# A change to a kernel

A Trainium2 kernel in Tile. Each change is traced through the code before it is run; then its result is given, and at the end why.

## The inputs

From the reference program:

~~~python
D_MODEL = 2048
BATCH = 1
SEQ = 128
DEPTH = 1
DEC_BATCH = 1
DEC_SEQ = 256
PAST_LEN = 128
GRID_W = 64
WA = 512
WB = 512
N_POOL_GROUPS = 4
POOL_GC = WB // N_POOL_GROUPS
POOL_WINDOWS = (2, 4, 8, 16)
WC = 1024
N_HEADS = 4
HEAD_DIM = WC // N_HEADS
CONV_A_WIDTH = 31
FFN_CONV_WIDTH = 3
D_FF = 5632
CHUNK = 64
N_BRANCH = 3
N_MOD = 6
EPS = 1e-6
FORGET_BIAS = 3.0
OFF_GLU = 0
OFF_POOL = OFF_GLU + 2 * WA
OFF_QKV = OFF_POOL + WB
OFF_OG = OFF_QKV + 3 * WC
OFF_GATES = OFF_OG + WC
OFF_MERGE = OFF_GATES + 4 * N_HEADS
N_IN = OFF_MERGE + N_BRANCH * D_MODEL
kernel_name = 'hybrid_diffusion_conv_pool_mlstm_step'
~~~

The reference program's inputs, by name, type and shape:

~~~text
x_prompt: float32 [1, 128, 2048]
x_sample: float32 [1, 256, 2048]
state_C: float32 [1, 1, 2, 4, 256, 256]
state_n: float32 [1, 1, 2, 4, 256]
state_m: float32 [1, 1, 2, 4]
c: float32 [1, 2048]
c_ctx: float32 [2048]
w_ada: float32 [1, 2048, 12288]
b_ada: float32 [1, 12288]
norm_mix_pre: float32 [1, 2048]
norm_mix_post: float32 [1, 2048]
norm_ffn_pre: float32 [1, 2048]
norm_ffn_post: float32 [1, 2048]
w_in: float32 [1, 2048, 11792]
b_in: float32 [1, 11792]
conv_a_w: float32 [1, 31, 512]
conv_a_b: float32 [1, 512]
ln_a_w: float32 [1, 512]
ln_a_b: float32 [1, 512]
w_a_out: float32 [1, 512, 2048]
w_pool: float32 [1, 4, 128, 512]
pool_scale: float32 [1, 2048]
mlstm_norm_w: float32 [1, 1024]
w_c_out: float32 [1, 1024, 2048]
w_out: float32 [1, 2048, 2048]
w_ffn_up: float32 [1, 2048, 11264]
ffn_conv_w: float32 [1, 3, 5632]
ffn_conv_b: float32 [1, 5632]
w_ffn_down: float32 [1, 5632, 2048]
~~~

## The kernel

This version passes the check below. Parts that the changes do not touch are left out, as marked.

~~~python
from collections import deque
from contextlib import ExitStack
import ml_dtypes
import numpy as np
import concourse.bacc as bacc
import concourse.bass as bass
import concourse.tile as tile
from concourse import bass_utils, mybir
from concourse._compat import with_exitstack
F32 = mybir.dt.float32
F32R = mybir.dt.float32r
BF16 = mybir.dt.bfloat16
AF = mybir.ActivationFunctionType
ALU = mybir.AluOpType
PSUM = bass.MemoryType.PSUM
P = 128
D = 2048
KD = D // P
SEQ = 128
LAT = 256
NT = SEQ + LAT
HW = NT + 2
GRID_W = 64
ROWS = LAT // GRID_W
WA = 512
WC = 1024
NH = 4
HD = WC // NH
TAPS = 31
HALF = TAPS // 2
DFF = 5632
NF = DFF // P
EPS = 1e-6
NEG = -1.0e30
PIECE = 1024
CBUF = HALF + (SEQ + HALF) + ROWS * (GRID_W + HALF)
# ... lines 37 to 43 stand in the diff
    ("norm_mix_post", KD),
    ("norm_ffn_pre", KD),
    ("norm_ffn_post", KD),
    ("b_in", 93),
    ("conv_a_w", 4 * TAPS),
    ("conv_a_b", 4),
    ("ln_a_w", 4),
    ("ln_a_b", 4),
    ("pool_scale", KD),
    ("mlstm_norm_w", 8),
    ("ffn_conv_w", 3 * NF),
    ("ffn_conv_b", NF),
    ("pool_edge", 26),
# ... lines 57 to 63 left out
T_GLU, T_POOL, T_Q, T_K, T_V, T_OG, T_GATE, T_MERGE = 0, 8, 12, 20, 28, 36, 44, 45
class Piece:
    def __init__(self, src, shape, use, after=None, before=None, vec=None, early=False, onload=None,
                 whole=False):
        self.src = src
        self.shape = shape
        self.use = use
        self.after = after or []
        self.before = before
        self.vec = vec
        self.early = early
        self.onload = onload
        self.whole = whole
@with_exitstack
def body(ctx: ExitStack, tc: tile.TileContext, i, o):
    nc = tc.nc
    ctx.enter_context(tc.manual_schedule())
    act, dve, pe, sync, gp = nc.scalar, nc.vector, nc.tensor, nc.sync, nc.gpsimd
    def open_pool(name, side):
        cm = tc.tile_pool(name=name, bufs=1, side=side, reuse_waits="tile")
# ... lines 84 to 86 left out
    cp = ctx.enter_context(tc.tile_pool(name="const", bufs=1, side="left"))
    wp = ctx.enter_context(tc.tile_pool(name="wp", bufs=1, side="left"))
    hp = ctx.enter_context(tc.tile_pool(name="hp", bufs=1, side="left"))
    psp = ctx.enter_context(tc.tile_pool(name="psp", bufs=1, space=PSUM))
    uid = [0]
    def name(base):
        uid[0] += 1
        return f"{base}{uid[0]}"
    def bank(b, shape=(P, 512)):
        return psp.tile(list(shape), F32, name=name("ps"), tag=f"bank{b}")
    rot = {"acc": 3, "bg": 0}
    def accbank():
        rot["acc"] = (rot["acc"] + 1) % 4
        return bank(rot["acc"])
    def bgbank():
        rot["bg"] = (rot["bg"] + 1) % 4
        return bank(4 + rot["bg"])
    def tmp(tag="t", n=NT, bufs=4, dt=F32):
        return cp.tile([P, n], dt, name=name(tag), tag=tag, bufs=bufs)
    vec = cp.tile([P, NV], F32, name="vec")
    condT = cp.tile([P, KD, 2], F32, name="condT")
    ident = cp.tile([P, P], F32, name="ident")
    identb = cp.tile([P, P], BF16, name="identb")
    pair = cp.tile([4, 2], F32, name="pair")
    ones = cp.tile([P, P], F32, name="ones")
    eps = cp.tile([P, 1], F32, name="eps")
    S1 = cp.tile([P, KD, 2], F32, name="S1")
    H1 = cp.tile([P, KD, 2], F32, name="H1")
    MODR = cp.tile([P, 4, KD, 2, 2], F32, name="MODR")
# ... lines 116 to 122 stand in the diff
    dve.memset(eps, EPS)
    def v(n, c=0, w=1):
        return vec[:, VOFF[n] + c : VOFF[n] + c + w]
    def vb(n, c, w):
        return v(n, c, w).unsqueeze(2).broadcast_to([P, w, 2])
    def split(hi, lo, src):
        act.activation(hi, src, AF.Copy)
        dve.tensor_sub(lo, src, hi.bitcast(F32))
    class Pair:
        def __init__(self, pool, shape, tag, bufs=1):
            self.hi = pool.tile(shape, F32R, name=name(tag + "h"), tag=tag + "h", bufs=bufs)
            self.lo = pool.tile(shape, F32R, name=name(tag + "l"), tag=tag + "l", bufs=bufs)
    def mm3(out, wh, wl, x, xl, first, last):
        pe.matmul(out, wh, x, start=first, stop=False, skip_group_check=True)
        pe.matmul(out, wh, xl, start=False, stop=False, skip_group_check=True)
        pe.matmul(out, wl, x, start=False, stop=last, skip_group_check=True)
    NRAW, NHI, NLO, AHEAD = 4, 3, 3, 2
    ERAW, EHI, EAHEAD = 6, 4, 3
    stream = []
    bgq = [deque(), deque(), deque()]
    def run_stream():
        n = len(stream)
        raws, his, vraws = {}, {}, {}
        free = {True: ERAW, False: NRAW}
        def load(j):
            pc = stream[j]
            if pc.early:
                t = app.tile([P, PIECE], F32, name=name("eraw"), tag="eraw", bufs=ERAW)
            else:
                t = wp.tile([P, PIECE], F32, name=name("raw"), tag="raw", bufs=NRAW)
            f = int(np.prod(pc.shape))
            dst = t[:, :f]
            if len(pc.shape) > 1:
                dst = dst.rearrange("p (a b) -> p a b", a=pc.shape[0])
            if pc.onload is not None:
                pc.onload()
            sync.dma_start(dst, pc.src)
            raws[j] = (t, f)
            free[pc.early] -= 1
        def dosplit(j):
            pc = stream[j]
            t, f = raws.pop(j)
            if pc.whole:
                src = t[:, :f]
                if len(pc.shape) > 1:
                    src = src.rearrange("p (a b) -> p a b", a=pc.shape[0])
                his[j] = (src, None)
                return
            free[pc.early] += 1
# ... lines 172 to 174 left out
            if pc.early:
                hi = app.tile([P, PIECE], F32R, name=name("ehi"), tag="ehi", bufs=EHI)
                lo = app.tile([P, PIECE], F32R, name=name("elo"), tag="elo", bufs=EHI)
            else:
                hi = wp.tile([P, PIECE], F32R, name=name("whi"), tag="whi", bufs=NHI)
                lo = wp.tile([P, PIECE], F32R, name=name("wlo"), tag="wlo", bufs=NLO)
# ... lines 181 to 189 left out
        mmj = [j for j in range(n) if stream[j].vec is None]
        state = {"ld": 0, "sp": 0}
        def load_ahead():
            while state["ld"] < n and free[stream[state["ld"]].early]:
                load(state["ld"])
                state["ld"] += 1
        def split_to(j):
            while state["sp"] < min(j, n):
                dosplit(state["sp"])
                state["sp"] += 1
# ... lines 200 to 202 left out
        for q, j in enumerate(mmj):
            pc = stream[j]
# ... lines 205 to 211 left out
            pc.use(*his.pop(j))
            if pc.whole:
                free[pc.early] += 1
# ... lines 215 to 217 left out
            pend = list(pc.after)
            for b in bgq:
                if b:
                    b.popleft()()
            if len(bgq[2]) > 2:
                bgq[2].popleft()()
# ... lines 224 to 227 left out
    def flush_bg(which=(0, 1, 2)):
        for w in which:
            while bgq[w]:
                bgq[w].popleft()()
# ... lines 232 to 235 left out
    gp.dma_start(ident, i["ident"])
    gp.dma_start(identb, i["identb"])
    gp.dma_start(pair, i["pair"])
    def sqrt_table():
        act.activation(tmp("dm", 1, bufs=1), eps, AF.Sqrt)
# ... lines 241 to 244 left out
    gp.memset(cs4.bitcast(F32), 0.0)
    dve.tensor_mul(cs, condT, sg)
    act.activation(cs4[:, :, 0:2], cs, AF.Copy)
    dve.tensor_sub(cs4[:, :, 2:4], cs, cs4[:, :, 0:2].bitcast(F32))
    R = {}
    def token_sums(ps, ss, first, last):
        for t in range(3):
            pe.matmul(ps[:, 384 + t : 385 + t], ss[:, t * P : (t + 1) * P], ones[:, 0:1], start=first and t == 0,
                      stop=last, skip_group_check=True)
    def token_scale(ps, key):
        c = tmp("rc", 3, bufs=1)
        act.activation(c, ps[:, 384:387], AF.Sqrt, bias=eps, scale=1.0 / D)
        dve.reciprocal(c, c)
        for t in range(3):
            pe.matmul(ps[:, t * P : (t + 1) * P], c[:, t : t + 1].broadcast_to([P, P]), ident, start=t == 0, stop=True,
                      skip_group_check=True)
        r = cp.tile([P, NT], F32, name=name("r"), tag="rscale")
        act.activation(r, ps[:, :NT], AF.Copy)
        R[key] = r
    def rms_scale(ss, key, ps):
        token_sums(ps, ss, True, True)
        token_scale(ps, key)
    def sumsq_tile(ss, src, first):
        if first:
            act.activation(ss, src, AF.Square)
        else:
            t = tmp()
            act.activation(t, src, AF.Square)
            dve.tensor_add(ss, ss, t)
    def rms1_part(k):
        def f():
            if k == 0:
                R["ss1"] = cp.tile([P, NT], F32, name="ss1", tag="ss")
            sumsq_tile(R["ss1"], x1[:, k], k == 0)
        return f
    def rms1_end():
        ps = bank(7)
        pe.matmul(ps[:, :NT], ones, R["ss1"], start=True, stop=True)
        t = tmp()
        act.activation(t, ps[:, :NT], AF.Sqrt, bias=eps, scale=1.0 / D)
# ... lines 285 to 290 stand in the diff
            st["t"] = tmp()
            dve.tensor_mul(st["t"], x1[:, k], R["r1"])
        def p2():
# ... lines 294 to 300 stand in the diff
        def p3():
            dve.tensor_sub(hx[k].lo, st["t"], hx[k].hi.bitcast(F32))
        return p1, p2, p3
    ada = {}
    def ada_use(g, q):
        def f(hi, lo):
            if q == 0:
                ada[g] = bank(4 + g % 2)
            ps = ada[g]
            for a in range(2):
                k = 2 * q + a
                if lo is None:
                    pe.matmul(ps[0:2], cs[:, k], hi[:, a], start=False, stop=k == KD - 1, skip_group_check=True)
                    continue
                pe.matmul(ps, cs4[:, k], hi[:, a], start=k == 0, stop=False, skip_group_check=True)
                pe.matmul(ps, cs4[:, k], lo[:, a], start=False, stop=k == KD - 1, skip_group_check=True)
        return f
    def ada_rows(g):
        def f():
            row = app.tile([4, 512], F32, name=name("row"), tag="row", bufs=2)
            act.activation(row, ada[g][0:4, :], AF.Copy)
            if g < 7:
                bgq[1].append(lambda: None)
            bgq[1].append(lambda: ada_cols(g, row))
        return f
    def ada_cols(g, row):
        ps = bank(6)
        for c in range(4):
            pe.matmul(ps[:, 2 * c : 2 * c + 2], row[:, c * P : (c + 1) * P], pair, start=True, stop=True,
                      skip_group_check=True)
        bgq[1].append(lambda: ada_mod(g, ps))
    def ada_mod(g, ps):
        k = 2 * g
        pv = ps[:, 0:8].rearrange("p (k c) -> p k c", c=2)
        dve.scalar_tensor_tensor(S1[:, k : k + 2], pv[:, 0:2], 1.0, vb("b_ada", KD + k, 2), ALU.add, ALU.add)
        dve.tensor_mul(S1[:, k : k + 2], S1[:, k : k + 2], vb("norm_mix_pre", k, 2))
        dve.tensor_add(H1[:, k : k + 2], pv[:, 2:4], vb("b_ada", k, 2))
# ... lines 338 to 343 left out
        if g < 7:
            bgq[1].extend((a1, both(a2, b1), both(b2, a3), b3))
        else:
            a1()
            b1()
            bgq[1].extend((both(a2, b2), both(a3, b3)))
    bgq[0].append(lambda: None)
    for k in range(0, KD, 3):
        bgq[0].append(lambda k=k: [rms1_part(c)() for c in range(k, min(k + 3, KD))])
    bgq[0].append(rms1_end)
    acc = {}
    EARLY = (T_GATE, T_GLU + 4, T_GLU, T_GLU + 5)
    def early_use(g):
        def f(hi, lo):
            for c, t in enumerate(EARLY):
                if g == 0:
                    acc["z", t] = bank(c)
                w = slice(c * P, (c + 1) * P)
                for a in range(2):
                    k = 2 * g + a
                    mm3(acc["z", t][:, :NT], hi[:, a, w], lo[:, a, w], hx[k].hi, hx[k].lo, k == 0, k == KD - 1)
        return f
    def early_piece(g, **kw):
        return Piece(i["w_in0"][g], (2, 512), early_use(g), **kw)
    def part_use(t, b, k0, k1):
        def f(hi, lo):
            if k0 == 0:
                acc["z", t] = bank(b)
            ps = acc["z", t][:, :NT]
            for k in range(k0, k1):
                mm3(ps, hi[:, k - k0], lo[:, k - k0], hx[k].hi, hx[k].lo, k == 0, k == KD - 1)
        return f
    def part_piece(t, b, k0, k1, **kw):
        return Piece(i["w_in"][t, :, k0:k1], (k1 - k0, P), part_use(t, b, k0, k1), **kw)
    TX, TY = T_GLU + 1, T_GLU + 6
    for g in range(8):
        for q in range(8):
            stream.append(Piece(i["w_ada1"][g, :, 2 * q : 2 * q + 2], (2, 512), ada_use(g, q), early=True,
                                whole=g < 2 and q % 2 == 1,
                                after=[ada_rows(g)] if q == 7 else None,
                                onload=(lambda c=q // 2: load_x(c)) if g == 0 and q % 2 else None))
            if q == 2 and g > 1:
                stream.append(early_piece(g - 2))
# ... lines 387 to 410 left out
    def dense_use(key, part, nparts, x=None):
        def f(hi, lo):
            src = x if x is not None else hx
# ... lines 414 to 421 left out
    def dense(key, src, after, before=None, x=None):
        for part in range(2):
            stream.append(Piece(src[:, 8 * part : 8 * part + 8], (8, P), dense_use(key, part, 2, x),
                                after=after if part == 1 else None, before=before if part == 0 else None))
    def zt(t, after, before=None):
# ... lines 427 to 434 left out
    def rowt(n, tag, bufs=1, p=36):
# ... lines 436 to 445 left out
        act.activation(e, e, AF.Exp, scale=-1.0)
# ... lines 447 to 525 left out
        ps = bgbank()
# ... lines 527 to 531 left out
        ps = bgbank()
# ... lines 533 to 546 left out
    def za_after(c):
        def f():
            b = cv("cbuf", CBUF)
            gp.memset(b, 0.0)
            ps, s, bias = acc[("z", T_GLU + c)], glu["s", c], v("b_in", T_GLU + c)
# ... lines 552 to 562 left out
    def conv_part(c, q):
        def f():
            b = glu["b", c]
            if q == 0:
                glu["acc"] = Z["p"].tile([P, CPOS], F32, name=name("cacc"), tag="cacc")
# ... lines 568 to 624 left out
    def pool_after(g):
        def f():
# ... lines 627 to 636 left out
            def ctx_sum():
                cur = b0
                step = 1
                off = 0
# ... lines 641 to 660 left out
            def row(tl, r, m=1):
# ... lines 662 to 689 left out
    HDS = {}
# ... lines 691 to 720 left out
    def v_use(h, part):
        def f(hi, lo):
# ... lines 723 to 725 left out
            outs = (b0[:, 0:HD], b0[:, HD : 2 * HD], b1[:, 0:HD])
            for a in range(4):
                k = 4 * part + a
                for t in range(3):
                    xh, xl = hx[k].hi[:, t * P : (t + 1) * P], hx[k].lo[:, t * P : (t + 1) * P]
# ... lines 731 to 745 left out
    def head_parts(h):
        W = {}
# ... lines 748 to 752 left out
        def s1():
# ... lines 754 to 756 left out
            for d in range(2):
                ps = bank(4 + d)
                r = 32 * d + h
                pe.matmul(ps, ident[0:36, r : r + 1].broadcast_to([36, P]), Z["NM"], start=True, stop=False,
                          skip_group_check=True)
# ... lines 762 to 770 left out
            for c in range(2):
                pe.matmul(psy[:, 0:SEQ], k[c][:, 0:SEQ], q[c][:, 0:SEQ], start=c == 0, stop=c == 1,
                          skip_group_check=True)
            for c in range(2):
                pe.matmul(psy[:, SEQ + c * P : SEQ + (c + 1) * P], k[c][:, 0:SEQ], ident, start=False, stop=True,
                          skip_group_check=True)
            W["sx"], W["sy"] = psx, psy
        def s2():
            for d in range(2):
                D = zp.tile([P, 512], F32, name=name("D"), tag="DA" if d == 0 else "DB")
                full, part = half[d]
# ... lines 782 to 784 left out
        def s3():
            for d in range(2):
                D = W["D", d]
                full, part = half[d]
                off = LAT * (full - 1)
                dve.tensor_mul(D[:, 0:LAT], D[:, 0:LAT], W["sx"][:, off : off + LAT])
                off = LAT * (part - 1) + P * (part - 1)
# ... lines 792 to 798 left out
        def unit_pe(n):
            d, t = units[n]
            D, vt = W["D", d], HDS["v", h]
            full, part = half[d]
# ... lines 803 to 819 left out
        def unit_post(n):
# ... lines 821 to 827 left out
            dn = tmp("dn", 1, bufs=2)
# ... lines 829 to 854 left out
        def s11():
            ss = W["ss"]
# ... lines 857 to 881 left out
    stream.append(early_piece(7, before=early_end, after=[open_z, gates_after, zb_after(0), za_after(0), zb_after(1)]))
    stream.append(part_piece(TX, 7, 14, 16, after=[za_after(1)]))
    stream.append(part_piece(TY, 4, 14, 16, after=[zb_after(2)]))
# ... lines 885 to 887 left out
    for h in range(NH):
        for part in range(4):
            stream.append(Piece(i["w_v"][h, :, 4 * part : 4 * part + 4], (4, HD), v_use(h, part),
                                before=v_before(h) if part == 0 else None,
                                after=[v_after(h)] if part == 3 else None))
# ... lines 893 to 909 left out
        conditions(lambda n: pool.tile([P, PIECE], F32, name=name("cb"), tag=f"cb{n}"))
    def conditions(alloc):
        MX["junk"], MX["silu"] = alloc(4), 0
        MX["cb"] = [[alloc(2 * c + h) for h in range(2)] for c in range(2)]
        def part(c, h):
# ... lines 915 to 917 left out
                dve.tensor_mul(t, t, MX["junk"])
# ... lines 919 to 921 left out
        for c in range(2):
            for h in range(2):
                part(c, h)
    def gate_after(n, b):
        def f():
            t = T_MERGE + 16 * b + n
            s = tmp("sig", bufs=3)
            act.activation(s, acc[("z", t)][:, :NT], AF.Sigmoid, bias=v("b_in", t))
            MX["s", b] = s
        return f
    def ab_use(n):
        def f(hi, lo):
            ps, ps2 = bgbank(), bgbank()
            MX["a"], MX["b"] = ps, ps2
            x = Z["ya"]
            for k in range(4):
                mm3(ps[:, :NT], hi[:, k], lo[:, k], x.hi[:, k], x.lo[:, k], k == 0, k == 3)
            g = n // 4
            x = Z["pl"]
            mm3(ps2[:, :NT], hi[:, 4], lo[:, 4], x.hi[:, g], x.lo[:, g], True, True)
        return f
    def ab_after(n):
        def f():
            m = MX["p"].tile([P, NT], F32, name=name("mix"), tag=f"mix{n}")
            dve.tensor_mul(m, MX["s", 0], MX["a"][:, :NT])
            t = tmp()
            dve.scalar_tensor_tensor(t, MX["b"][:, :NT], v("pool_scale", n), MX["s", 1], ALU.mult, ALU.mult)
# ... lines 949 to 951 left out
    def c_use(n):
        def f(hi, lo):
            ps = bgbank()
            MX["c"] = ps
            x = Z["hc"]
            for k in range(8):
                mm3(ps[:, :NT], hi[:, k], lo[:, k], x.hi[:, k], x.lo[:, k], k == 0, k == 7)
        return f
    def c_after(n):
        def f():
            t = tmp()
# ... lines 963 to 965 left out
    def ada2(m, n, half):
        def f(raw):
            assert MX["silu"] == 4
            for c in range(2):
                dve.scalar_tensor_tensor(MX["junk"], raw, 1.0, MX["cb"][c][half], ALU.mult, ALU.mult,
                                         accum_out=MODR[:, m, n, c, half : half + 1])
        return f
    a2 = deque()
    for m in range(3):
        for n in range(KD):
            for half in range(2):
                a2.append(Piece(i["w_ada2"][m, n, :, PIECE * half : PIECE * (half + 1)], (PIECE,), None,
                                vec=ada2(m, n, half)))
    def interleave(k=1):
        for _ in range(k):
            if a2:
                stream.append(a2.popleft())
    for n in range(KD):
# ... lines 984 to 987 left out
        stream.append(Piece(i["w_br"][n, :, 0:5], (5, P), ab_use(n),
                            before={0: open_mx, KD - 1: lambda: split_mixes()}.get(n), after=[ab_after(n)]))
        stream.append(Piece(i["w_br"][n, :, 5:13], (8, P), c_use(n), after=[c_after(n)]))
    mixp = [None] * KD
    X = {}
    def scaled(out, src, G, k):
        act.activation(out[:, :SEQ], src[:, :SEQ], AF.Copy, scale=G[:, k, 0:1])
        act.activation(out[:, SEQ:NT], src[:, SEQ:NT], AF.Copy, scale=G[:, k, 1:2])
    def scaled_v(out, src, G, k):
        dve.tensor_scalar_mul(out[:, :SEQ], src[:, :SEQ], G[:, k, 0:1])
        dve.tensor_scalar_mul(out[:, SEQ:NT], src[:, SEQ:NT], G[:, k, 1:2])
    def open_x():
        close_pool(br_cm[0])
        cm, pool = open_pool("xp", "left")
        ctx.push(cm)
        X["x"] = pool.tile([P, KD, NT], F32, name="x2")
        X["p"] = pool
        for c in range(4):
            gp.dma_start(X["x"][:, 4 * c : 4 * c + 4], i["xT"][:, 4 * c : 4 * c + 4])
        for k in range(NMIX0, KD):
            split_mix(k)
# ... lines 1009 to 1015 stand in the diff
    def split_mixes():
        for k in range(NMIX0):
            split_mix(k)
    mo = [None] * KD
    ss2 = cp.tile([P, NT], F32, name="ss2", tag="ss")
    def wo_after(n):
        def f():
            t = MX["p"].tile([P, NT], F32, name=name("mo"), tag=f"mix{n}")
            ps = acc[("wo", n)][:, :NT]
            mo[n] = t
            if n < KD - 1:
                scaled(t, ps, G1, n)
                sumsq_tile(ss2, ps, n == 0)
            else:
                R["sq"] = tmp()
                act.activation(R["sq"], ps, AF.Square)
                scaled(t, ps, G1, n)
            if n == KD - 2:
                sqrt_table()
                bgq[1].append(wo_sums)
                bgq[1].append(lambda: finish_ffn())
        return f
    def wo_sums():
        R["ps2"] = bgbank()
        token_sums(R["ps2"], ss2, True, False)
    for n in range(KD):
        dense(("wo", n), i["w_out"][n], [wo_after(n)], before=open_x if n == 0 else None, x=mixp)
        if n > 1:
            interleave(2)
        if n == KD - 2:
            assert not a2
    assert not a2
    def mod_sum(m):
        t = tmp("ms", 2 * KD, bufs=1).rearrange("p (k c) -> p k c", c=2)
        dve.tensor_add(t, MODR[:, m, :, :, 0], MODR[:, m, :, :, 1])
        return t
    def finish_g1():
        dve.tensor_add(G1, mod_sum(0), vb("b_ada", 2 * KD, KD))
        dve.tensor_mul(G1, G1, vb("norm_mix_post", 0, KD))
    def finish_ffn():
        dve.tensor_add(H2, mod_sum(1), vb("b_ada", 3 * KD, KD))
# ... lines 1057 to 1064 stand in the diff
        dve.tensor_add(out, src, X["x"][:, k])
    ss3 = cp.tile([P, NT], F32, name="ss3", tag="ss")
    HU = {}
    def h2_a(k):
        if k < KD:
            residual(k, mo[k], R["ps2"][:, :NT] if k == 0 else R["r2"], X["x"][:, k])
    def h2_b(k):
        if k < KD:
            x = X["x"][:, k]
# ... lines 1074 to 1080 stand in the diff
            if k == 0:
                act.activation(ss3, x, AF.Square)
            else:
                HU["s", k] = tmp()
                act.activation(HU["s", k], x, AF.Square)
    def h2_c(k):
        if k < KD:
            dve.tensor_sub(hx[k].lo, HU[k], hx[k].hi.bitcast(F32))
            if k:
                dve.tensor_add(ss3, ss3, HU["s", k])
    def h2_step(k):
        h2_a(k + 1)
        h2_b(k)
        h2_c(k)
    def open_f():
        flush_bg()
        token_sums(R["ps2"], R["sq"], False, True)
        token_scale(R["ps2"], "r2")
# ... lines 1099 to 1101 left out
    def close_mx():
        close_pool(mx_cm[0])
        cm, pool = open_pool("fp", "right")
        ctx.push(cm)
        F["p"] = pool
        rms_scale(ss3, "r3", bank((rot["acc"] + 1) % 4))
    fx = [None] * NF
    NUP0 = 6
    def up0_use(k):
        def f(hi, lo):
            for c in range(NUP0):
                if k == 0:
                    acc["up", c] = accbank() if c < 2 else bank(2 + c)
                w = slice(c * P, (c + 1) * P)
                mm3(acc["up", c][:, :HW], hi[:, w], lo[:, w], hx[k].hi, hx[k].lo, k == 0, k == KD - 1)
            h2_step(k + 2)
# ... lines 1118 to 1124 stand in the diff
        def f():
            bgq[2].extend((first, taps, last))
        def first():
            pu, pg = acc[("up", 2 * n)], acc[("up", 2 * n + 1)]
            r = R["r3"]
            hb = tmp("hb", 4, bufs=2)
            act.activation(hb[:, 0:2], pu[:, NT:HW], AF.Copy)
            act.activation(hb[:, 2:4], pg[:, NT:HW], AF.Copy)
            g = tmp()
            dve.tensor_mul(g, pg[:, :NT], r)
            u = tmp()
            dve.tensor_mul(u, pu[:, :NT], r)
            st.update(hb=hb, g=g, u=u)
        def taps():
            g, hb = st["g"], st["hb"]
            act.activation(g[:, :SEQ], g[:, :SEQ], AF.Identity, bias=hb[:, 2:3])
            act.activation(g[:, SEQ:], g[:, SEQ:], AF.Identity, bias=hb[:, 3:4])
            y = tmp()
            w = [v("ffn_conv_w", 3 * n + j) for j in range(3)]
            act.activation(y, g, AF.Identity, bias=v("ffn_conv_b", n), scale=w[1])
            st["y"] = y
            for dst, src, wj in (
                ((1, SEQ), (0, SEQ - 1), w[0]),
                ((0, SEQ - 1), (1, SEQ), w[2]),
                ((SEQ + GRID_W, NT), (SEQ, NT - GRID_W), w[0]),
                ((SEQ, NT - GRID_W), (SEQ + GRID_W, NT), w[2]),
            ):
                a = y[:, dst[0] : dst[1]]
                dve.scalar_tensor_tensor(a, g[:, src[0] : src[1]], wj, a, ALU.mult, ALU.add)
        def last():
            y, u, hb = st["y"], st["u"], st["hb"]
            act.activation(y, y, AF.Gelu_apprx_tanh)
            t = f_tile(n)
            dve.scalar_tensor_tensor(t[:, :SEQ], u[:, :SEQ], hb[:, 0:1], y[:, :SEQ], ALU.add, ALU.mult)
# ... lines 1159 to 1164 stand in the diff
                acc["up", t] = accbank()
            for a in range(8):
                k = 8 * part + a
                mm3(acc["up", t][:, :HW], hi[:, a], lo[:, a], hx[k].hi, hx[k].lo, k == 0, k == KD - 1)
# ... lines 1169 to 1175 stand in the diff
            a3.append(Piece(i["w_ada2"][3, n, :, PIECE * half : PIECE * (half + 1)], (PIECE,), None,
                            vec=ada2(3, n, half)))
    for t in range(NUP0, 2 * NF):
        for part in range(2):
# ... lines 1180 to 1295 stand in the diff
    kk, n = w.shape
    return np.ascontiguousarray(w.reshape(kk // P, P, n // P, P).transpose(2, 1, 0, 3))
def _layout(a):
    f = np.float32
    w_in, b_in = a["w_in"][0], a["b_in"][0]
    og = 2 * WA + 512 + 3 * WC
    ga = og + WC
    mg = ga + 4 * NH
    gw = np.zeros((D, P), f)
    gb = np.zeros((P,), f)
    for src, dst in ((0, 0), (2, 32), (1, 64), (3, 96)):
        gw[:, dst : dst + NH] = w_in[:, ga + src * NH : ga + (src + 1) * NH]
        gb[dst : dst + NH] = b_in[ga + src * NH : ga + (src + 1) * NH]
    w_in_t = _tiles(np.concatenate([w_in[:, :ga], gw, w_in[:, mg:]], axis=1))
    b_in_t = np.concatenate([b_in[:ga], gb, b_in[mg:]])
    early = w_in_t[[T_GATE, T_GLU + 4, T_GLU, T_GLU + 5]]
    w_in0 = np.ascontiguousarray(early.reshape(4, P, 8, 2, P).transpose(2, 1, 3, 0, 4)).reshape(8, P, 2, 512)
    vo = 2 * WA + 512 + 2 * WC
    w_v = np.ascontiguousarray(w_in[:, vo : vo + WC].reshape(KD, P, NH, HD).transpose(2, 1, 0, 3))
    b_v = np.ascontiguousarray(b_in[vo : vo + WC].reshape(NH, HD))
    w_ada = a["w_ada"][0].reshape(D, 6, D)
    pair = np.stack([w_ada[:, 1], w_ada[:, 0]], axis=1).reshape(KD, P, 2, 8, 256)
    w_ada1 = np.ascontiguousarray(pair.transpose(3, 1, 0, 2, 4).reshape(8, P, KD, 512))
    w_ada2 = np.ascontiguousarray(w_ada[:, 2:6].transpose(1, 2, 0)).reshape(4, KD, P, D)
    w_br = np.concatenate(
        [
            _tiles(a["w_a_out"][0]),
            np.stack([a["w_pool"][0][n // 4][:, (n % 4) * P : (n % 4 + 1) * P] for n in range(KD)])[:, :, None, :],
            _tiles(a["w_c_out"][0]),
        ],
        axis=2,
    )
    up = _tiles(a["w_ffn_up"][0])
# ... lines 1329 to 1341 stand in the diff
        "norm_mix_post": _ft(a["norm_mix_post"][0]),
        "norm_ffn_pre": _ft(a["norm_ffn_pre"][0]),
        "norm_ffn_post": _ft(a["norm_ffn_post"][0]),
        "b_in": _ft(b_in_t),
        "conv_a_w": a["conv_a_w"][0].reshape(TAPS, 4, P).transpose(2, 1, 0).reshape(P, -1),
        "conv_a_b": _ft(a["conv_a_b"][0]),
        "ln_a_w": _ft(a["ln_a_w"][0]),
        "ln_a_b": _ft(a["ln_a_b"][0]),
        "pool_scale": _ft(a["pool_scale"][0]),
        "mlstm_norm_w": _ft(a["mlstm_norm_w"][0]),
        "ffn_conv_w": a["ffn_conv_w"][0].reshape(3, NF, P).transpose(2, 1, 0).reshape(P, -1),
        "ffn_conv_b": _ft(a["ffn_conv_b"][0]),
    }
# ... lines 1355 to 1359 left out
    vecs["pool_edge"] = np.broadcast_to(np.array(edge, f), (P, len(edge)))
    vec = np.ascontiguousarray(np.concatenate([vecs[n] for n, _ in VEC_PARTS], axis=1).astype(f, copy=False))
    x = np.concatenate([a["x_prompt"][0], a["x_sample"][0]], axis=0)
    xT = np.ascontiguousarray(x.T.reshape(KD, P, NT).transpose(1, 0, 2))
    cond2 = np.stack([a["c_ctx"], a["c"][0]])
    condT = np.ascontiguousarray(cond2.reshape(2, KD, P).transpose(2, 1, 0))
    cn = np.concatenate([a["state_C"][0, 0], a["state_n"][0, 0][..., None]], axis=-1)
    cn = np.ascontiguousarray(cn.reshape(2, NH, 2, P, HD + 1).transpose(1, 3, 0, 2, 4))
    m0 = np.zeros((36, 1), f)
    m0[0:NH, 0] = a["state_m"][0, 0, 0]
    m0[32 : 32 + NH, 0] = a["state_m"][0, 0, 1]
    s, t = np.arange(P)[:, None], np.arange(P)[None, :]
    fwd = np.where(s <= t, 0.0, NEG)
    bwd = np.where(s >= t, 0.0, NEG)
    mask = np.stack([fwd, bwd], axis=1).astype(ml_dtypes.bfloat16)
    ident = np.eye(P, dtype=f)
    pairm = np.array([[1, 0], [0, 1], [1, 0], [0, 1]], f)
    return {
        "xT": xT, "condT": condT, "cond2": cond2, "vec": vec, "w_ada1": w_ada1, "w_ada2": w_ada2, "w_in": w_in_t,
        "w_v": w_v, "b_v": b_v, "w_br": w_br, "w_out": _tiles(a["w_out"][0]), "w_in0": w_in0, "w_up0": w_up0, "w_up": w_up, "w_down": w_down,
        "cn": cn, "m0": m0, "mask": mask,
        "ident": ident, "identb": ident.astype(ml_dtypes.bfloat16), "pair": pairm,
    }
def kernel(**inputs):
    a = {n: np.asarray(x) for n, x in inputs.items()}
# ... lines 1385 to 1396 stand in the diff
        np.ascontiguousarray(y[:SEQ])[None],
        np.ascontiguousarray(y[SEQ:])[None],
        np.ascontiguousarray(cn[..., :HD])[None, None],
        np.ascontiguousarray(cn[..., HD])[None, None],
        np.ascontiguousarray(np.stack([m[0:NH], m[32 : 32 + NH]]))[None, None],
    )
~~~

## The check

Each version is built for the chip and then run in the instruction-level simulator with its race detector on. The run must end, and the outputs must be finite and agree with the reference within bounds. A version can fail by a data race, a semaphore race, a deadlock, NaN or inf, wrong values, a read of memory that it has not written, or a refusal by the build. The simulator fills memory that was never written with NaN and refuses most reads of bytes that still belong to an earlier tile. Tile gives a tile its slot at its first write; tiles of one tag take their slots in the order in which the code first writes them, while other ready work may be reordered; a deadlock over slots is found when the kernel is built. The race detector takes semaphore waits and drains, with what follows from them, as order. Queue order serves between TensorE's matmuls and transposes, except in the row-tile case below; on another engine it does not order a compute instruction's write after an earlier compute instruction's read, whatever the distance. It also counts as data races, when nothing orders them, two engines on one PSUM bank and 32-partition quadrant, reads included; two matmuls from different row tiles of one tiling mode into one bank and quadrant; and two Pool instructions in which different Q7 cores both read or both write the same 16 partitions, the cores being counted from each operand's start partition. A wait on an engine's compute instruction covers its earlier compute instructions. Most reads of SBUF or PSUM bytes last written under another tensor's name are refused, padding included.

## Change 1, to the kernel above

~~~diff
--- before.py
+++ after.py
@@ -37,7 +37,8 @@
 CPOS = CBUF - 2 * HALF
 CLAT0 = HALF + SEQ + HALF
 CROW = GRID_W + HALF
-GROUPS = (6, 5, 5)
+HALF_D = 1024
+NB = 512
 VEC_PARTS = (
     ("b_ada", 6 * KD),
     ("norm_mix_pre", KD),
@@ -116,7 +117,9 @@
     G1 = cp.tile([P, KD, 2], F32, name="G1")
     S2 = cp.tile([P, KD, 2], F32, name="S2")
     H2 = cp.tile([P, KD, 2], F32, name="H2")
-    G2 = cp.tile([P, KD, 2], F32, name="G2")
+    G2 = cp.tile([P, 2, KD], F32, name="G2")
+    dp = ctx.enter_context(tc.tile_pool(name="dp", bufs=1, space=bass.MemoryType.DRAM))
+    G2D = dp.tile([2, D], F32, name="G2D")
     act.dma_start(condT, i["condT"])
     act.dma_start(vec, i["vec"])
     dve.memset(ones, 1.0)
@@ -285,6 +288,13 @@
         R["r1"] = app.tile([P, NT], F32, name="r1")
         dve.reciprocal(R["r1"], t)
     hx = [None] * KD
+    class Two:
+        pass
+    def h_pair(tag, n):
+        t = hp.tile([P, 2, n], F32R, name=name("hx"), tag=tag)
+        pr = Two()
+        pr.hi, pr.lo = t[:, 0], t[:, 1]
+        return pr
     def make_h(k):
         st = {}
         def p1():
@@ -294,7 +304,7 @@
             t = st["t"]
             act.activation(t[:, :SEQ], t[:, :SEQ], AF.Identity, bias=H1[:, k, 0:1], scale=S1[:, k, 0:1])
             act.activation(t[:, SEQ:], t[:, SEQ:], AF.Identity, bias=H1[:, k, 1:2], scale=S1[:, k, 1:2])
-            pr = Pair(hp, [P, HW], f"hx{k}")
+            pr = h_pair(f"hx{k}", HW)
             pr.hi, pr.lo = pr.hi[:, :NT], pr.lo[:, :NT]
             act.activation(pr.hi, t, AF.Copy)
             hx[k] = pr
@@ -1009,7 +1019,7 @@
         finish_g1()
     NMIX0 = 10
     def split_mix(k):
-        pr = Pair(hp, [P, HW], f"hx{k}")
+        pr = h_pair(f"hx{k}", HW)
         split(pr.hi[:, :NT], pr.lo[:, :NT], mix[k])
         pr.hi, pr.lo = pr.hi[:, :NT], pr.lo[:, :NT]
         mixp[k] = pr
@@ -1057,8 +1067,10 @@
         dve.scalar_tensor_tensor(S2, mod_sum(2), 1.0, vb("b_ada", 4 * KD, KD), ALU.add, ALU.add)
         dve.tensor_mul(S2, S2, vb("norm_ffn_pre", 0, KD))
     def finish_g2():
-        dve.tensor_add(G2, mod_sum(3), vb("b_ada", 5 * KD, KD))
-        dve.tensor_mul(G2, G2, vb("norm_ffn_post", 0, KD))
+        g = G2.rearrange("p c k -> p k c")
+        dve.tensor_add(g, mod_sum(3), vb("b_ada", 5 * KD, KD))
+        dve.tensor_mul(g, g, vb("norm_ffn_post", 0, KD))
+        bgq[0].append(g2_rows)
     F = {}
     def residual(k, src, r, out):
         dve.tensor_mul(src, src, r)
@@ -1074,7 +1086,7 @@
             u = tmp("sig", HW, bufs=3)
             scaled(u, x, S2, k)
             act.activation(u[:, NT:], H2[:, k], AF.Copy)
-            pr = Pair(hp, [P, HW], f"hx{k}")
+            pr = h_pair(f"hx{k}", HW)
             act.activation(pr.hi, u, AF.Copy)
             hx[k] = pr
             HU[k] = u
@@ -1118,7 +1130,7 @@
         return f
     def f_tile(n):
         if n % 3 == 0:
-            F["t"] = F["p"].tile([P, 3, NT], F32, name=name("f"), tag=f"f{n // 3}")
+            F["t"] = F["p"].tile([P, min(3, NF - n), NT], F32, name=name("f"), tag=f"f{n // 3}")
         return F["t"][:, n % 3]
     def up_after(n):
         st = {}
@@ -1159,6 +1171,9 @@
             dve.scalar_tensor_tensor(t[:, SEQ:], u[:, SEQ:], hb[:, 1:2], y[:, SEQ:], ALU.add, ALU.mult)
             fx[n] = t
         return f
+    def turn_x2():
+        for c in range(4):
+            bgq[0].extend(x2_rows(c))
     def up_use(t, part):
         def f(hi, lo):
             if part == 0:
@@ -1169,7 +1184,7 @@
         return f
     for k in range(KD):
         stream.append(Piece(i["w_up0"][k], (NUP0 * P,), up0_use(k), before=open_f if k == 0 else None,
-                            after=[close_mx] + [up_after(n) for n in range(NUP0 // 2)] if k == KD - 1 else None))
+                            after=[close_mx, turn_x2] + [up_after(n) for n in range(NUP0 // 2)] if k == KD - 1 else None))
     a3 = deque()
     for n in range(KD):
         for half in range(2):
@@ -1180,116 +1195,119 @@
             bf = None
             if t == NUP0 + 2 and part == 0:
                 bf = lambda: conditions(
-                    lambda n: F["p"].tile([P, 3 * NT], F32, name=name("cb"), tag=f"f{10 + n}")[:, :PIECE])
+                    lambda n: F["p"].tile([P, 3 * NT], F32, name=name("cb"), tag=f"f{9 + n}")[:, :PIECE])
             elif t == 2 * NF - 1 and part == 1:
                 bf = lambda: down_start()
+            elif t == NUP0 + 50 and part == 0:
+                bf = lambda: finish_g2()
             stream.append(Piece(i["w_up"][t - NUP0, :, 8 * part : 8 * part + 8], (8, P), up_use(t, part), before=bf,
                                 after=[up_after(t // 2)] if t % 2 and part else None))
         if t > NUP0 + 8 and a3:
             stream.append(a3.popleft())
     assert not a3
-    fo = [None] * KD
-    ss4 = cp.tile([P, NT], F32, name="ss4", tag="ss")
+    ss4 = cp.tile([P, 3, 4], F32, name="ss4")
+    sp4 = cp.tile([P, 3], F32, name="sp4")
     DN = {}
+    fo = {}
+    def x2_rows(c):
+        src = X["x"][:, 4 * c : 4 * c + 4]
+        dst = src.rearrange("p k t -> p (k t)")
+        banks = []
+        def turn():
+            for t in range(3):
+                ps = bgbank()
+                for a in range(4):
+                    pe.transpose(ps[:, a * P : (a + 1) * P], src[:, a, t * P : (t + 1) * P], ident)
+                banks.append(ps)
+        def put():
+            for t in range(3):
+                act.activation(dst[:, t * NB : (t + 1) * NB], banks[t], AF.Copy)
+                X["r", t, c] = dst[:, t * NB : (t + 1) * NB]
+        return [turn, put]
+    def g2_rows():
+        ps = bgbank()
+        pe.transpose(ps[0 : 2 * KD, 0:P], G2.rearrange("p c k -> p (c k)"), ident)
+        row = tmp("g2r", P, bufs=1)
+        act.activation(row[0 : 2 * KD], ps[0 : 2 * KD, 0:P], AF.Copy)
+        gp.dma_start(G2D.rearrange("c (k p) -> (c k) p", p=P), row[0 : 2 * KD])
+        g2_load(0)
+    def g2_load(h):
+        t = F["p"].tile([P, 2, HALF_D], F32, name=name("gb"), tag="gb")
+        for c in range(2):
+            gp.dma_start(t[:, c], G2D[c : c + 1, HALF_D * h : HALF_D * (h + 1)].broadcast_to([P, HALF_D]))
+        DN["g", h] = t
     def down_start():
         down_split(0)
         down_split(1)
-        finish_g2()
-    class Two:
-        pass
     def down_split(s):
-        if s >= len(GROUPS) * NF:
+        if s >= 2 * NF:
             return
-        pr = Two()
-        pr.hi = hp.tile([P, NT], F32R, name=name("fsh"), tag=f"hx{s % 3}l")
-        pr.lo = hp.tile([P, NT], F32R, name=name("fsl"), tag=f"hx{3 + s % 3}l")
+        pr = h_pair(f"hx{s % 3}", NT)
         split(pr.hi, pr.lo, fx[s % NF])
         DN["f", s] = pr
-    def down_use(gi, n0, ng, k):
+    def down_mm(ps, x, hi, lo, t, b, first, last):
+        xh, xl = x.hi[:, t * P : (t + 1) * P], x.lo[:, t * P : (t + 1) * P]
+        w = slice(b * NB, (b + 1) * NB)
+        pe.matmul(ps, xh, hi[:, w], start=first, stop=False, skip_group_check=True)
+        pe.matmul(ps, xl, hi[:, w], start=False, stop=False, skip_group_check=True)
+        pe.matmul(ps, xh, lo[:, w], start=False, stop=last, skip_group_check=True)
+    def down_use(h, k):
         def f(hi, lo):
             if k == 0:
-                if gi == 0:
-                    DN["free"] = [4, 5, 6, 7] + [(rot["acc"] + c) % 4 for c in range(1, 5)]
-                use = DN["free"][:ng]
-                DN["free"] = DN["free"][ng:] + use
-                DN["ps", gi] = [bank(b) for b in use]
-            s = gi * NF + k
-            x = DN.pop(("f", s))
-            down_split(s + 2)
-            if gi == 2 and k >= NF - 3:
+                acc4 = [(rot["acc"] + c) % 4 for c in range(1, 5)]
+                free = [4, 5, 6, 7] + acc4[:2] if h == 0 else acc4[2:] + [4, 5, 6, 7]
+                DN["ps", h] = [bank(b) for b in free]
+            ps = DN["ps", h]
+            x = DN.pop(("f", h * NF + k))
+            down_split(h * NF + k + 2)
+            if h == 1 and k >= NF - 3:
                 DN["last"] = DN.get("last", []) + [(k, hi, lo, x)]
                 if k == NF - 1:
-                    down_last(n0, ng)
+                    down_last(ps)
                 return
-            for a in range(ng):
-                w = slice(a * P, (a + 1) * P)
-                mm3(DN["ps", gi][a][:, :NT], hi[:, w], lo[:, w], x.hi, x.lo, k == 0, k == NF - 1)
+            for t in range(3):
+                for b in range(2):
+                    down_mm(ps[2 * t + b], x, hi, lo, t, b, k == 0, k == NF - 1)
+                if k == NF - 1:
+                    for b in range(2):
+                        down_out(h, t, b, ps[2 * t + b])
             if k == NF - 1:
-                down_after(gi, n0, ng)
-        return f
-    on_pe = {k: n for n, k in enumerate(range(1, 14, 2))}
-    pss = {}
-    def out_tile(k):
-        return hp.tile([P, NT], F32, name=name("ot"), tag=f"hx{k}l")
-    def pe_start(k):
-        pss[k] = bank(DN["free"][1 + on_pe[k] % 7])
-        pe.matmul(pss[k][:, :NT], ident, X["x"][:, k], start=True, stop=False, skip_group_check=True)
-    def down_last(n0, ng):
-        rs = bank(DN["free"][0])
-        for k in list(on_pe)[:2]:
-            pe_start(k)
-        for a in range(ng):
-            ps = DN["ps", 2][a][:, :NT]
-            w = slice(a * P, (a + 1) * P)
-            for k, hi, lo, x in DN["last"]:
-                mm3(ps, hi[:, w], lo[:, w], x.hi, x.lo, False, k == NF - 1)
-            q = tmp()
-            act.activation(q, ps, AF.Square)
-            if a < ng - 1:
-                dve.tensor_add(ss4, ss4, q)
-            else:
-                token_sums(rs, ss4, True, False)
-            t = hp.tile([P, NT], F32, name=name("fo"), tag=f"hx{n0 + a}h")
-            scaled_v(t, ps, G2, n0 + a)
-            fo[n0 + a] = t
-        token_sums(rs, q, False, True)
-        token_scale(rs, "r4")
-    def down_after(gi, n0, ng):
-        for a in range(ng):
-            t = hp.tile([P, NT], F32, name=name("fo"), tag=f"hx{n0 + a}h")
-            ps = DN["ps", gi][a][:, :NT]
-            sumsq_tile(ss4, ps, n0 + a == 0)
-            (scaled if a % 2 else scaled_v)(t, ps, G2, n0 + a)
-            fo[n0 + a] = t
-        if gi == 1:
-            sqrt_table()
-    n0 = 0
-    off = 0
-    for gi, ng in enumerate(GROUPS):
+                g2_load(1)
+                sqrt_table()
+        return f
+    def down_out(h, t, b, ps):
+        n = 2 * h + b
+        junk = hp.tile([P, NB], F32, name=name("junk"), tag="hx15")
+        act.activation(junk, ps, AF.Square, accum_out=ss4[:, t, n : n + 1])
+        g = hp.tile([P, NB], F32, name=name("fo"), tag=f"hx{3 + 4 * t + n}")
+        dve.tensor_mul(g, ps, DN["g", h][:, min(t, 1), b * NB : (b + 1) * NB])
+        fo[t, n] = g
+    def down_last(ps):
+        for t in range(3):
+            for b in range(2):
+                for k, hi, lo, x in DN["last"]:
+                    down_mm(ps[2 * t + b], x, hi, lo, t, b, False, k == NF - 1)
+                down_out(1, t, b, ps[2 * t + b])
+                if b == 0:
+                    sp = sp4[:, t : t + 1]
+                    dve.tensor_add(sp, ss4[:, t, 0:1], ss4[:, t, 1:2])
+                    dve.tensor_add(sp, sp, ss4[:, t, 2:3])
+                    dve.tensor_scalar(sp, sp, 1.0 / D, EPS, ALU.mult, ALU.add)
+            if t:
+                down_finish(t - 1)
+        down_finish(2)
+    def down_finish(t):
+        r = tmp("r4", 1, bufs=3)
+        act.activation(r, ss4[:, t, 3:4], AF.Sqrt, bias=sp4[:, t : t + 1], scale=1.0 / D)
+        dve.reciprocal(r, r)
+        for n in range(4):
+            g = fo[t, n]
+            dve.scalar_tensor_tensor(g, g, r, X["r", t, n], ALU.mult, ALU.add)
+            (sync if n % 2 else act).dma_start(o["y"][t * P : (t + 1) * P, n * NB : (n + 1) * NB], g)
+    for h in range(2):
         for k in range(NF):
-            w = ng * P
-            src = i["w_down"][:, off : off + w]
-            off += w
-            stream.append(Piece(src, (w,), down_use(gi, n0, ng, k)))
-        n0 += ng
+            stream.append(Piece(i["w_down"][h, k], (HALF_D,), down_use(h, k)))
     run_stream()
-    def finish(k):
-        t = out_tile(k)
-        if k in on_pe:
-            pe.matmul(pss[k][:, :NT], ident, fo[k], start=False, stop=True, skip_group_check=True)
-            act.activation(t, pss[k][:, :NT], AF.Copy)
-            act.dma_start(o["y"][k], t)
-        else:
-            dve.tensor_add(t, fo[k], X["x"][:, k])
-            sync.dma_start(o["y"][k], t)
-    rest = deque(k for k in on_pe if k not in pss)
-    for k in range(KD):
-        dve.tensor_mul(fo[k], fo[k], R["r4"])
-        if k:
-            finish(k - 1)
-        while rest and len(pss) < 7 + k:
-            pe_start(rest.popleft())
-    finish(KD - 1)
 def _ft(a):
     return np.ascontiguousarray(a.reshape(-1, P).T)
 def _tiles(w):
@@ -1329,13 +1347,7 @@
     w_up = np.ascontiguousarray(np.stack([up[:NF], up[NF:]], axis=1).reshape(2 * NF, P, KD, P))
     w_up0 = np.ascontiguousarray(w_up[:6].transpose(2, 1, 0, 3)).reshape(KD, P, 6 * P)
     w_up = w_up[6:]
-    dn = a["w_ffn_down"][0].reshape(NF, P, D)
-    parts = []
-    n0 = 0
-    for ng in GROUPS:
-        parts.append(dn[:, :, n0 * P : (n0 + ng) * P].transpose(1, 0, 2).reshape(P, -1))
-        n0 += ng
-    w_down = np.ascontiguousarray(np.concatenate(parts, axis=1))
+    w_down = np.ascontiguousarray(a["w_ffn_down"][0].reshape(NF, P, 2, HALF_D).transpose(2, 0, 1, 3))
     vecs = {
         "b_ada": _ft(a["b_ada"][0]),
         "norm_mix_pre": _ft(a["norm_mix_pre"][0]),
@@ -1385,12 +1397,12 @@
     ins = _layout(a)
     nc = bacc.Bacc("TRN2", target_bir_lowering=False, num_devices=1)
     i = {n: nc.dram_tensor(n, x.shape, mybir.dt.from_np(x.dtype), kind="ExternalInput").ap() for n, x in ins.items()}
-    outs = {"y": (KD, P, NT), "cn_out": (NH, 2, 2, P, HD + 1), "m_out": (36, 1)}
+    outs = {"y": (NT, D), "cn_out": (NH, 2, 2, P, HD + 1), "m_out": (36, 1)}
     o = {n: nc.dram_tensor(n, s, F32, kind="ExternalOutput").ap() for n, s in outs.items()}
     with tile.TileContext(nc) as tc:
         body(tc, i, o)
     r = bass_utils.run_bass_kernel_spmd(nc, [ins], core_ids=[0]).results[0]
-    y = np.ascontiguousarray(np.asarray(r["y"]).reshape(D, NT).T)
+    y = np.asarray(r["y"])
     cn = np.asarray(r["cn_out"]).transpose(1, 0, 2, 3, 4).reshape(2, NH, HD, HD + 1)
     m = np.asarray(r["m_out"])[:, 0]
     return (
~~~

### Trace

1. The hunks, in order.
 - Constants: `GROUPS` goes; `HALF_D = 1024` and `NB = 512` come in.
 - `G2` becomes `[P, 2, KD]`; a DRAM pool `dp` holds `G2D [2, D]`.
 - `h_pair` makes one F32R tile `[P, 2, n]` under tag `hx{k}` in place of the `hx{k}h`/`hx{k}l` tiles, in `make_h`, `split_mix` and `h2_b`.
 - `finish_g2` writes through a rearranged view and queues `g2_rows` on `bgq[0]`.
 - `f_tile` shrinks the last tile.
 - `turn_x2` queues `x2_rows(0..3)` on `bgq[0]`, in the `after` list of the last `w_up0` piece, before `up_after(0..2)`.
 - `conditions` moves from tags f10..f14 to f9..f13; `finish_g2` moves to `t == 56`.
 - The down projection is turned round: activations stationary, weights moving, six banks per half, with new `ss4`, `sp4`, `junk`, `gb`, `fo` and a row-major `y`.
 - The host side reshapes `w_down` and `y`.

2. `h_pair`. With n = HW = 386 the tile takes 2·386·4 = 3088 bytes, the same as the two 1544-byte tiles before it. `pr.hi, pr.lo = t[:, 0], t[:, 1]` are 2-D views. In `make_h` only the first 384 columns are written, and `[:, :NT]` limits the reads to them. In `h2_b` all 386 are written. No read reaches unwritten padding.

3. `f_tile`. For n = 42, `min(3, 44 - 42)` gives 2, and the indices are 0 and 1. Tag f14 is then 768 fp32 per partition, too small for a 1024-element condition tile, hence `9 + n`. Does f9 collide with data? f9 holds n = 27..29, first written after t = 55. `a3` has 32 pieces, appended for t = 15..46, so with four raw slots the condition reads are emitted well before. `finish_g2` at t = 56 also follows them. This closes.

4. `w_down[h, k]` is `[P, 1024]`, matching `(HALF_D,)`. In `down_mm` the stationary operand is `xh [128 features, 128 tokens]` and the moving one `hi[:, w]`, 512 wide. The output is 512 fp32, exactly one 2 KiB bank, as the Trainium skill's PSUM page allows. The three products match `mm3`.

5. Down banks. For h = 0 the six are 4..7 and the two oldest accumulator banks; those held t = 84 and 85, while `first` of n = 43 still reads the other two. For h = 1 they are `acc4[2:] + [4..7]`; the occupants of 4..7 were read by `down_out` at k = 43 of h = 0, emitted earlier. No conflict here.

6. Output tags. `3 + 4 * t + n` runs over 3..14, `junk` uses 15, and the split tiles use 0..2. `down_start` runs before part 1 of t = 87, which reads hx8..hx15 only, so hx0 and hx1 have seen their last read. `dve.tensor_mul(g, ps, ...)` has one PSUM input, which is legal for VectorE.

7. Norm. `sp` sums columns 0, 1 and 2, is scaled by 1/D and gets EPS. `down_finish` adds column 3 through `scale=1.0 / D, bias=sp`. The total is the mean square plus EPS. The residual `X["r", t, n]` holds tokens t and channels 512n..512n+511, the same block as `fo[t, n]`. Values agree.

8. `g2_rows`. Input `[128, 32]`, output `ps[0:32, 0:128]`, row c·16+k, matching `(c k) p` of `G2D`. `g2_load` reads `G2D` after that write, through a tracked DRAM tile. `gb` is reloaded at the end of h = 0 after its readers are emitted. It adds 8 KiB to `fp`, less 1536 bytes from f14; the total over all pools cannot be formed, since other allocations are left out.

9. `x2_rows`. `turn` takes `ps = bgbank()` three times and transposes 12 blocks; `put` copies the three banks back over the same bytes of X, after all reads of that group. The ordering of X is through tracked accesses. The remaining question is who holds banks 4..7 at that moment.

10. Occupants. In `up0_use`, `acc["up", c] = accbank() if c < 2 else bank(2 + c)`. So up 2, 3, 4, 5 sit in banks 4, 5, 6, 7. Their readers are in `first` of `up_after`: n = 0 reads up 0 and 1, n = 1 reads banks 4 and 5, n = 2 reads banks 6 and 7. `bgbank` rotates over exactly 4..7, and `psp` has `bufs=1`, so each bank tag has one slot.

11. The queue by hand. The `after` list runs `close_mx`, `turn_x2`, then the three `up_after`. Then `bgq[0]` holds turn0, put0, turn1, put1 and so on; `bgq[2]` holds first0, taps0, last0, first1, taps1, last1, first2, taps2, last2. A trip pops one entry of each queue in order, and a second of `bgq[2]` while more than two remain.
 - Trip 1: turn0, first0, taps0.
 - Trip 2: put0, last0, first1.
 - Trip 3: turn1, taps1, last1.
 - Trip 4: put1, then first2.
 The exact place where the `after` list is called is left out, but turn0 comes ahead of first1 and first2 whichever trip it starts on, because `bgq[0]` is popped first and `bgq[2]` only reaches first2 after several pops.

12. Does turn0 get its banks? Any three consecutive banks of the four include at least one of {6, 7}, whatever `rot["bg"]` is. That bank's old tile is released only after first2 has read it. So the first transpose into that bank waits for first2.

13. Can first2 run meanwhile? It starts with `act.activation(hb[:, 0:2], pu[:, NT:HW], AF.Copy)` on ScalarE, with `pu` in bank 6 and `pg` in bank 7. put0, emitted on trip 2, is also on ScalarE and reads `banks[t]`, which turn0 has to write. `tc.manual_schedule()` is entered at the top of `body`, so engine streams follow the written order; the Trainium skill says the ScalarE queue is strict FIFO. Then put0 waits for turn0 on TensorE, turn0 waits for the release of bank 6 or 7, the release waits for first2, and first2 sits behind put0.

14. Could an earlier flush break the cycle? `flush_bg()` in `open_f` runs before up0, and the printed lines show no flush between the last `w_up0` piece and trip 1. TensorE is stuck as well: the `up_use` matmuls for t = 6 follow turn0. If a scheduler were free to lift first2 above put0, the cycle would open; the manual schedule speaks against that.

15. Weighing. Layout, norm, tags and the down banks close. The one fault is placement: `turn_x2` asks for three of banks 4..7 while up 2..5 still wait there for readers written later. It holds for every value of the rotation and does not depend on timing. The forecast is a cycle over the PSUM slots, most likely found at the build. The doubt left is whether written order is strictly kept.

Verdict before the run: it deadlocks (chance of passing: 14 in 100).

### Result

The version deadlocked.

~~~text
DeadlockException: Deadlock detected!
Tile ps1827_11249 (needed by I-11250, InstMatmult from kernel.py::1220) is waiting for a slot of tag 'bank6' of pool 'psp' (bufs=1); all of that tag's slots are held by ps1731_10668.
Tile raw1843_11327 (needed by I-11328, InstDMACopy from kernel.py::162) is waiting for a slot of tag 'raw' of pool 'wp' (bufs=4); all of that tag's slots are held by raw1816_11158, raw1819_11182, raw1822_11206, raw1836_11283.
If the tiles on a line above must be live at the same time, raise bufs= for their tag or give some of them another tag.
  line 1402, in kernel: with tile.TileContext(nc) as tc:
~~~

## Trying a fix

Steps 10 to 13 found this: `ps1827_11249` is the transposes' `bank6` tile and its holder `ps1731_10668` is up 4. The `raw` line, four held slots, is the stall behind it. `turn_x2` must be queued after `first2` is written; t = 16 leaves 20 trips.

~~~diff
--- before.py
+++ after.py
@@ -1185,5 +1185,5 @@
     for k in range(KD):
         stream.append(Piece(i["w_up0"][k], (NUP0 * P,), up0_use(k), before=open_f if k == 0 else None,
-                            after=[close_mx, turn_x2] + [up_after(n) for n in range(NUP0 // 2)] if k == KD - 1 else None))
+                            after=[close_mx] + [up_after(n) for n in range(NUP0 // 2)] if k == KD - 1 else None))
     a3 = deque()
     for n in range(KD):
@@ -1199,4 +1199,6 @@
             elif t == 2 * NF - 1 and part == 1:
                 bf = lambda: down_start()
+            elif t == NUP0 + 10 and part == 0:
+                bf = turn_x2
             elif t == NUP0 + 50 and part == 0:
                 bf = lambda: finish_g2()
~~~

`first2` is the seventh entry of `bgq[2]`, popped by about the fourth trip, so banks 4 to 7 have no reader left to write at t = 16. The eight turn and put entries then drain well before t = 56. The remaining risk is a fault hidden so far in the new down phase, or the DRAM round trip of `G2D`. Passing is somewhat likelier than not. Chance of passing: 68 in 100.

The patched version passed the check.

The run confirms the order: banks, `gb` space and the `G2D` round trip all passed; it was not run on a chip. It does not show how early `turn_x2` could be queued, and the two hunks were tested only together. The plan's "must be queued after `first2` is written" is stricter than needed: what counts is when the turn and put entries are popped and written, not when they are queued. The patch cures the fault and keeps the change's design; it only moves the transposes from the trips that begin at t = 6 to those that begin at t = 16. The other printed `bgbank` transposes, in `g2_rows`, wait until t = 56 and need no mending.

## Why change 1 failed

The deciding rule comes from the code and the message: with `bufs=1` a bank tag has one slot, released only after its tile's last reader, so that reader must not stand behind work that waits for the new tile. The trace reads `tc.manual_schedule()` as keeping the written order on each engine, and the message agrees with that. Before the change, no transposes of X were queued there, so up 2..5 kept banks 4..7 until `first` had read them.

On a chip. The build stops while the instructions are being ordered, so no program exists and nothing reaches a chip.

The trace in hindsight. The forecast was right, and step 13 decided it. One side remark of step 14 is false: `pend` is set after `pc.use` and directly ahead of the pops, so by the printed order turn0 is popped at the earliest after the part 0 matmuls of t = 6, and those of part 1 follow it; the cycle does not rest on this. Step 12 understates the fault: banks 4 and 5 also block, because first1 is written after put0. Any three consecutive banks include 4 or 5 as well, so lifting first2 alone above put0, as step 14 supposes, would not open the cycle; first1 would have to move too. Step 11 rested on left-out lines for where `pend` is called, and steps 13 and 14 assumed that the manual schedule keeps written order; the message bears out the cycle. The reason that step 3 gives for `9 + n` is wrong: a tag's slot is sized to its largest tile, so a condition tile would have fitted in f14 and only undone the saving there. The patched version keeps the lines that steps 2 to 9 look at, and it passed.

To carry over. When work queued in the background takes PSUM banks from a rotation, list who still holds each bank at that trip, and check that none of the holders' reads stands, on its own engine or through what it needs, behind the new tile's first write or behind work that waits for the new tile.
